# A change to a kernel

A Trainium2 kernel in Tile. Each change is traced through the code before it is run; then its result is given, and at the end why.

## The inputs

From the reference program:

~~~python
D_MODEL = 2048
BATCH = 1
SEQ = 256
DEPTH = 2
GRID_W = 64
CTX_LEN = 256
EXPAND = 2
D_INNER = EXPAND * D_MODEL
A_WIDTH = D_INNER // 2
H_A = 8
DV_A = A_WIDTH // H_A
DK_A = DV_A // 2
QK_WIDTH = H_A * DK_A
B_WIDTH = D_INNER - A_WIDTH
G_B = 8
GB_DIM = B_WIDTH // G_B
EVEN_IN = 2 * QK_WIDTH + 2 * A_WIDTH + 2 * B_WIDTH
C_WIDTH = D_INNER
ODD_IN = 4 * C_WIDTH
CONV_W = 3
CHUNK = 128
ROPE_BASE = 10000.0
EPS = 1e-6
N_EVEN = (DEPTH + 1) // 2
N_ODD = DEPTH // 2
kernel_name = "hybrid_retnet_fnet_shortconv_prefix_dit"
_drawn_inputs = setup_inputs
def setup_inputs(seed: int = 0) -> dict:
    key = jax.random.key(seed)
    ks = jax.random.split(key, 15)
    def nrm(k, shape, scale):
        return jax.random.normal(k, shape, jnp.float32) * scale
    base = jnp.asarray(np.log(-np.log1p(-2.0 ** (-5.0 - np.arange(H_A)))), jnp.float32)
    return {
        'x': nrm(ks[0], (BATCH, SEQ, D_MODEL), 1.0),
        'c': nrm(ks[1], (BATCH, D_MODEL), 1.0),
        'ctx': nrm(ks[2], (BATCH, CTX_LEN, D_MODEL), 1.0),
        'c_ctx': nrm(ks[3], (D_MODEL,), 1.0),
        'ada_w': nrm(ks[4], (DEPTH, D_MODEL, 3 * D_MODEL), 0.5 * D_MODEL ** -0.5),
        'ada_b': nrm(ks[5], (DEPTH, 3 * D_MODEL), 0.02),
        'norm_w': 1.0 + nrm(ks[6], (DEPTH, D_MODEL), 0.02),
        'ev_w_in': nrm(ks[7], (N_EVEN, D_MODEL, EVEN_IN), D_MODEL ** -0.5),
        'ret_decay_logit': base[None, None, :] + nrm(ks[8], (N_EVEN, 2, H_A), 0.1),
        'fno_w': nrm(ks[9], (N_EVEN, G_B, GB_DIM, GB_DIM), GB_DIM ** -0.5),
        'ev_w_out': nrm(ks[10], (N_EVEN, D_INNER, D_MODEL), D_INNER ** -0.5),
        'od_w_in': nrm(ks[11], (N_ODD, D_MODEL, ODD_IN), D_MODEL ** -0.5),
        'conv_w': nrm(ks[12], (N_ODD, CONV_W, C_WIDTH), CONV_W ** -0.5),
        'od_w_out': nrm(ks[13], (N_ODD, C_WIDTH, D_MODEL), C_WIDTH ** -0.5),
        'final_norm_w': 1.0 + nrm(ks[14], (D_MODEL,), 0.02),
    }
def setup_inputs(seed=0):
    import zlib
    import numpy as np
    out = dict(_drawn_inputs(seed))
    spreads = {}
    factors = {'norm_w': 4.967, 'final_norm_w': 2.785}
    for name, (base, spread) in spreads.items():
        noise = np.random.default_rng([zlib.crc32(name.encode()), seed]).standard_normal(out[name].shape)
        drawn = base * np.exp(spread * noise) if base else spread * noise
        out[name] = __import__('jax').numpy.asarray(drawn.astype(out[name].dtype))
    for name, factor in factors.items():
        out[name] = (out[name] * factor).astype(out[name].dtype)
    return out
~~~

## The kernel

This version passes the check below. Parts that the changes do not touch are left out, as marked.

~~~python
from contextlib import ExitStack
import numpy as np
import concourse.bass as bass
from concourse import mybir
F32 = mybir.dt.float32
F32R = mybir.dt.float32r
AF = mybir.ActivationFunctionType
ALU = mybir.AluOpType
AX = mybir.AxisListType
D = 2048
T = 256
H = 8
DK = 128
P = 128
EPS = 1e-6
C_C, C_CC, C_AB0, C_NW0, C_ABG, C_NW1, C_FNW, C_LOG, C_CV, C_SEL = 0, 16, 32, 64, 80, 144, 160, 176, 192, 288
N_COLS = 290
K_D, K_CK, K_SK, K_CQ, K_SQ = 0, 512, 768, 1024, 1280
N_CST = 1536
def body(tc, a, out):
    nc = tc.nc
    es = ExitStack()
    with es:
        const = es.enter_context(tc.tile_pool(name="const", bufs=1))
        acts = es.enter_context(tc.tile_pool(name="acts", bufs=1))
        wp = es.enter_context(tc.tile_pool(name="wp", bufs=3))
        pp = es.enter_context(tc.tile_pool(name="pp", bufs=3, space=bass.MemoryType.PSUM))
        ap = es.enter_context(tc.tile_pool(name="ap", bufs=2, space=bass.MemoryType.PSUM))
        def psum(name):
            return pp.tile([P, 2, 512], F32, tag="ps", name=name)
        def bank(name):
            return ap.tile([P, 512], F32, tag="bk", name=name)
        def act_tile(tag, name):
            return acts.tile([P, 2, 512], F32R, tag=tag, name=name)
        def mm(o, l, r, start, stop):
            nc.tensor.matmul(o, l, r, start=start, stop=stop, skip_group_check=True)
        def sub(o, x, hi):
            nc.vector.tensor_tensor(o, x, hi.bitcast(F32), op=ALU.subtract)
        def mul(o, x, y):
            nc.vector.tensor_tensor(o, x, y, op=ALU.mult)
        def add(o, x, y):
            nc.vector.tensor_tensor(o, x, y, op=ALU.add)
        def dif(o, x, y):
            nc.vector.tensor_tensor(o, x, y, op=ALU.subtract)
        cols = const.tile([P, N_COLS], F32, name="cols")
        nc.sync.dma_start(cols[:], a["cols"])
        ones = const.tile([P, P], F32, name="ones")
        nc.vector.memset(ones[:], 1.0)
        eps = const.tile([P, 1], F32, name="eps")
        nc.vector.memset(eps[:], EPS)
        gv = const.tile([P, 64], F32, name="gv")
        mods = const.tile([P, 64], F32, name="mods")
        lg = const.tile([P, 48], F32, name="lg")
        sc32 = const.tile([P, 16, 32], F32, name="sc32")
        def load_raw(src):
            raw = wp.tile([P, 2048], F32, tag="raw", name="raw")
            nc.sync.dma_start(raw[:], src)
            return raw
        def split_w(raw, spare=None):
            parts = []
            for pc in range(4):
                sl = raw[:, pc * 512:(pc + 1) * 512]
                if spare and pc == 3:
                    hi, lo = spare()
                else:
                    hi = wp.tile([P, 512], F32R, tag="whi", bufs=6, name="whi")
                    lo = wp.tile([P, 512], F32R, tag="wlo", bufs=6, name="wlo")
                nc.scalar.copy(hi[:], sl)
                sub(lo[:], sl, hi[:])
                parts.append((hi, lo))
            return parts
        tasks, stages = [], []
        turn = [0]
        quiet = [False]
        often = [True]
        def bg():
            if quiet[0]:
                return
            turn[0] ^= 1
            if tasks and (turn[0] or often[0]):
                tasks.pop(0)()
        def hook():
            if stages:
                f = stages.pop(0)
                if f is not None:
                    f()
        def group_t(wd, i0, nkt, streams):
            ps = [psum("gT") for _ in streams]
            for kt in range(nkt):
                raw = load_raw(wd[i0 + kt])
                bg()
                for pc, (hi, lo) in enumerate(split_w(raw)):
                    for k2 in range(2):
                        kc = kt * 8 + pc * 2 + k2
                        fst, lst = kc == 0, kc == nkt * 8 - 1
                        for t, st in zip(ps, streams):
                            x = st[kc // 2]
                            for m in range(2):
                                c0 = k2 * 256 + m * 128
                                mm(t[:, m, :], hi[:, c0:c0 + 128], x[:, kc % 2, :], fst, False)
                                mm(t[:, m, 0:256], lo[:, c0:c0 + 128], x[:, kc % 2, 0:256], False, lst)
                    if pc % 2:
                        hook()
            return ps
# ... lines 105 to 120 left out
        def group_n(wd, i0, streams):
            ps = [psum("gN") for _ in streams]
            for kt in range(4):
                raw = load_raw(wd[i0 + kt])
                bg()
                for pc, (hi, lo) in enumerate(split_w(raw)):
                    kc = kt * 4 + pc
                    fst, lst = kc == 0, kc == 15
                    for t, st in zip(ps, streams):
                        x = st[kc // 2]
                        for m in range(2):
                            xh = x[:, kc % 2, m * 128:m * 128 + 128]
                            xl = x[:, kc % 2, 256 + m * 128:256 + m * 128 + 128]
                            mm(t[:, m, :], xh, hi[:], fst, False)
                            mm(t[:, m, :], xl, hi[:], False, False)
                            mm(t[:, m, :], xh, lo[:], False, lst)
                    if pc % 2:
                        hook()
            return ps
        def lr(pool, t, name="t2", bufs=5, ring=5):
            r = pool.tile([P, 2, 256], F32, tag="t2", bufs=ring, name="lr_r")
            nc.scalar.copy(r[:], t[:, :, 256:512])
            s = pool.tile([P, 2, 256], F32, tag=name, bufs=bufs, name=name)
            add(s[:], t[:, :, 0:256], r[:])
            return s
        def rstd_bc(pool, ps_sum, n):
            r = pool.tile([P, 256], F32, tag="rstd", bufs=2, name="rstd")
            nc.scalar.activation(r[:], ps_sum, AF.Sqrt, bias=eps[:], scale=1.0 / n)
            nc.vector.reciprocal(r[:], r[:])
            return r
        def modulate(pool, dst, x, col, shift, rs):
            t = pool.tile([P, 256], F32, tag="modt", bufs=3, name="modt")
            nc.vector.scalar_tensor_tensor(t[:], x, col, rs[:], op0=ALU.mult, op1=ALU.mult)
            nc.scalar.activation(dst[:, 0:256], t[:], AF.Identity, bias=shift)
            nc.vector.scalar_tensor_tensor(dst[:, 256:512], t[:], shift, dst[:, 0:256].bitcast(F32),
                                           op0=ALU.add, op1=ALU.subtract)
        def split_act(dst, y):
            nc.scalar.copy(dst[:, :, 0:256], y)
            sub(dst[:, :, 256:512], y, dst[:, :, 0:256])
        hx = [act_tile(f"hx{e}", f"hx{e}") for e in range(8)]
        hc = [act_tile(f"c{e}", f"hc{e}") for e in range(8)]
        r_es = ExitStack()
        rp = r_es.enter_context(tc.tile_pool(name="ret", bufs=1))
        xT = [acts.tile([P, 4, 256], F32, tag=f"a{q}", name=f"xT{q}") for q in range(4)]
        cT = [acts.tile([P, 4, 256], F32, tag=f"a{4 + q}", name=f"cT{q}") for q in range(4)]
        def load_x(tiles, src):
            for q in range(4):
                nc.sync.dma_start(tiles[q][:], src[:, q * 4:q * 4 + 4, :])
        def load_ada(e):
            got = []
            for kq in range(4):
                src = a["ada0"][e * 4 + kq]
                if kq % 2:
                    raw = (rp.tile([P, 2048], F32, tag="v", bufs=1, name="raw") if kq == 1
                           else wp.tile([P, 2048], F32, tag="scb", bufs=1, name="raw"))
                    nc.sync.dma_start(raw[:], src)
                else:
                    raw = load_raw(src)
                got.append(raw)
            return got
        def norm_sums(tiles, rs, ps):
            acc = rp.tile([P, 4, 256], F32, tag="m4", bufs=2, name="nacc")
            for q in range(4):
# ... lines 184 to 186 left out
                sq = rp.tile([P, 4, 256], F32, tag="m4", bufs=2, name="sq4")
# ... lines 188 to 194 left out
        scol = const.tile([P, 32], F32, name="scol")
# ... lines 196 to 199 left out
        rs_x = rp.tile([P, 256], F32, tag="rstd", bufs=2, name="rs_x")
        rs_c = rp.tile([P, 256], F32, tag="rstd", bufs=2, name="rs_c")
# ... lines 202 to 204 left out
        gp, pq = bank("gemv"), bank("pq")
        def gemv(raw, kq):
            for t in range(4):
                mm(gp[32 * t:32 * t + 32, :], sc32[:, kq * 4 + t, :], raw[:, t * 512:t * 512 + 512], kq == 0, kq == 3)
        def gather():
            gs = rp.tile([P, 512], F32, tag="cst", name="gs")
            nc.vector.tensor_copy(gs[:], gp[:])
            return gs
        def modulation(e, gs):
            for n in range(4):
                mm(gp[:, 2 * n:2 * n + 2], gs[:, n * 128:n * 128 + 128], cols[:, C_SEL:C_SEL + 2], True, True)
            md = rp.tile([P, 4, 2], F32, tag="md", bufs=2, name="md")
            add(md[:, 0:2, :], gp[:, 0:4].rearrange("p (n s) -> p n s", s=2),
                cols[:, C_AB0 + 2 * e:C_AB0 + 2 * e + 2].unsqueeze(2).to_broadcast([P, 2, 2]))
            add(md[:, 2:4, :], gp[:, 4:8].rearrange("p (n s) -> p n s", s=2),
                cols[:, C_AB0 + 16 + 2 * e:C_AB0 + 18 + 2 * e].unsqueeze(2).to_broadcast([P, 2, 2]))
            mul(md[:, 0:2, :], md[:, 0:2, :],
                cols[:, C_NW0 + 2 * e:C_NW0 + 2 * e + 2].unsqueeze(2).to_broadcast([P, 2, 2]))
            return md
        def mod_stream(e, md, s):
            dst, src, rs = ((hx, xT, rs_x), (hc, cT, rs_c))[s]
            for k2 in range(2):
                kc = 2 * e + k2
                modulate(rp, dst[e][:, k2, :], src[kc // 4][:, kc % 4, :], md[:, k2, s:s + 1],
                         md[:, 2 + k2, s:s + 1], rs)
        def main_k(e, k2, w):
            hi, lo = w
            kc = 2 * e + k2
            for x, blocks in ((hx[e], kq_x), (hc[e], k_c)):
                xh, xl = x[:, k2, 0:256], x[:, k2, 256:512]
                for c0, t, m in blocks:
                    o = t[:, m * 256:m * 256 + 256]
                    mm(o, hi[:, c0:c0 + 128], xh, kc == 0 and m == 0, False)
                    mm(o, hi[:, c0:c0 + 128], xl, False, False)
                    mm(o, lo[:, c0:c0 + 128], xh, False, kc == 15)
        def main_v(e, k2, w):
            hi, lo = w
            kc = 2 * e + k2
            for x, t in ((hx[e], pvx), (hc[e], pvc)):
                for m in range(2):
                    xh, xl = x[:, k2, m * 128:m * 128 + 128], x[:, k2, 256 + m * 128:256 + m * 128 + 128]
                    mm(t[:, m, :], xh, hi[:], kc == 0, False)
                    mm(t[:, m, :], xl, hi[:], False, False)
                    mm(t[:, m, :], xh, lo[:], False, kc == 15)
        kq_x = [(0, pk[:, 0, :], 0), (128, pk[:, 0, :], 1), (256, pq, 0), (384, pq, 1)]
        k_c = [(0, pk[:, 1, :], 0), (128, pk[:, 1, :], 1)]
        def prepare(e, raws):
            for kq in range(4):
                gemv(raws[kq], kq)
            return modulation(e, gather())
        def spare():
            return (rp.tile([P, 512], F32R, tag="sga", bufs=2, name="whi"),
                    rp.tile([P, 512], F32R, tag="ot", bufs=2, name="wlo"))
# ... lines 258 to 291 left out
        cst = rp.tile([P, N_CST], F32, tag="cst", name="cst")
        nc.sync.dma_start(cst[:], a["cst"])
        scb = wp.tile([P, 2048], F32, tag="scb", bufs=1, name="scb")
        nc.sync.dma_start(scb[:], a["cb"])
        nc.scalar.activation(scb[:], scb[:], AF.Silu)
        def mk_task(j):
            def f():
                raw = load_raw(a["adaT"][j])
                nc.vector.tensor_tensor_reduce(out=raw[:], in0=raw[:], in1=scb[:], scale=1.0, scalar=0.0,
                                               op0=ALU.mult, op1=ALU.add, accum_out=gv[:, j:j + 1])
            return f
# ... lines 303 to 307 left out
        def masks(h):
            m = rp.tile([P, 4, 256], F32, tag="m4", bufs=2, name="mask")
            t1 = rp.tile([P, 512], F32, tag="t2", bufs=5, name="mt")
            t2 = rp.tile([P, 512], F32, tag="t2", bufs=5, name="mt")
# ... lines 312 to 321 left out
        def rope(t, tag, cc, ss):
            sw = rp.tile([P, 2, 256], F32, tag="t2", bufs=5, name="sw")
            nc.scalar.copy(sw[0:64, :, :], t[64:128, :, :])
            nc.scalar.copy(sw[64:128, :, :], t[0:64, :, :])
            o = rp.tile([P, 2, 256], F32, tag=tag, bufs=1, name=tag)
            mul(o[:], t, cst[:, cc:cc + 256].unsqueeze(1).to_broadcast([P, 2, 256]))
            mul(sw[:], sw[:], cst[:, ss:ss + 256].unsqueeze(1).to_broadcast([P, 2, 256]))
            add(o[:], o[:], sw[:])
            return o
        def retention(hh, m, q, k, kc, v):
            got = {}
            def scores():
                for j2, src in enumerate((k, kc)):
                    S = bank("S")
                    for jc in range(2):
                        mm(S[:, jc * 256:jc * 256 + 256], src[:, hh, jc * 128:jc * 128 + 128], q[:, hh, :], True, True)
                    mx = m[:, 2 * j2:2 * j2 + 2, :].rearrange("p a b -> p (a b)")
                    mul(mx, S[:], mx)
            def values():
                o = got["o"] = bank("o")
                vv = v()
                for e in range(2):
                    for jc in range(4):
                        mm(o[:, e * 256:e * 256 + 256], vv[:, jc, hh * 256 + e * 128:hh * 256 + e * 128 + 128],
                           m[:, jc, :], jc == 0, jc == 3)
                sq = got["sq"] = rp.tile([P, 2, 256], F32, tag="t2", bufs=5, name="sq")
                nc.scalar.square(sq[:], o[:].rearrange("p (e t) -> p e t", e=2))
                add(sq[:, 0, :], sq[:, 0, :], sq[:, 1, :])
            def norm():
                ps = bank("ss")
                mm(ps[:, 0:256], ones[:], got["sq"][:, 0, :], True, True)
                rs = rstd_bc(rp, ps[:, 0:256], 256)
                t = got["t"] = rp.tile([P, 2, 256], F32, tag="ot", bufs=2, name="ot")
                mul(t[:], got["o"][:].rearrange("p (e t) -> p e t", e=2), rs[:].unsqueeze(1).to_broadcast([P, 2, 256]))
            return scores, values, norm, got
        def silu_lr(pool, t, tag, nb=2):
            s = lr(pool, t)
            g = pool.tile([P, 2, 256], F32, tag=tag, bufs=nb, name=tag)
            nc.scalar.activation(g[:], s[:], AF.Silu)
            return g
        hf = [None] * 8
        xd = const.tile([P, 16], F32, name="xd")
        def fold_x(e):
            s = rp.tile([P, 2, 256], F32, tag="t2", bufs=5, name="hs")
            add(s[:], hx[e][:, :, 0:256].bitcast(F32), hx[e][:, :, 256:512].bitcast(F32))
            eo = rp.tile([P, 2, 256], F32, tag="t2", bufs=5, name="eo")
            add(eo[:, :, 1:128], s[:, :, 1:128], s[:, :, 255:128:-1])
            dif(eo[:, :, 129:256], s[:, :, 1:128], s[:, :, 255:128:-1])
            add(eo[:, :, 0:1], s[:, :, 0:1], s[:, :, 128:129])
            dif(eo[:, :, 128:129], s[:, :, 0:1], s[:, :, 128:129])
            hf[e] = act_tile(f"c{e}", f"hf{e}")
            split_act(hf[e], eo[:])
            nc.vector.tensor_scalar(xd[:, 2 * e:2 * e + 2].unsqueeze(2), eo[:, :, 128:129], 2.0, None, op0=ALU.mult)
        w0 = a["w0"]
        iw = [0]
        yA = [None] * 8
        for pr in range(4):
            mk = [masks(2 * pr), masks(2 * pr + 1)]
            vbox = []
            def keys():
                tk, tkc = group_t(w0, iw[0], 2, [hx, hc])
                iw[0] += 2
                return rope(lr(rp, tk)[:], "k", K_CK, K_SK), lr(rp, tkc, "kc", 1)
            def queries():
                tq, = group_t(w0, iw[0], 2, [hx])
                iw[0] += 2
                return rope(lr(rp, tq)[:], "q", K_CQ, K_SQ)
            def values():
                pv = group_n(w0, iw[0], [hx, hc])
                iw[0] += 4
                return pv
            def keep(pv):
                v = rp.tile([P, 4, 512], F32, tag="v", bufs=1, name="v")
                vbox.append(v)
                nc.scalar.copy(v[:, 0:2, :], pv[0][:])
                nc.scalar.copy(v[:, 2:4, :], pv[1][:])
            def heads():
                return [retention(hh, mk[hh], q, k, kc, lambda: vbox[0]) for hh in range(2)]
            if pr == 0:
                kc = rp.tile([P, 2, 256], F32, tag="kc", bufs=1, name="kc")
# ... lines 402 to 407 left out
            elif pr < 3:
# ... lines 409 to 411 left out
                stages += [None, h0[0], None, h1[0], None, None, None, None]
                stages += [None, h0[1], None, h0[2], None, h1[1], None, h1[2]]
                keep(values())
            else:
                quiet[0] = True
                k, kc = keys()
                keep(values())
                stages += [(lambda e=e: fold_x(e)) for e in range(4)]
                q = queries()
                h0, h1 = heads()
                stages += [h0[0], lambda: fold_x(4), h0[1], lambda: fold_x(5), h0[2], h1[0], lambda: fold_x(6), h1[1]]
            sga = []
            for hh in range(2):
                tg, = group_t(w0, iw[0], 2, [hx])
                iw[0] += 2
                sga.append(silu_lr(rp, tg, "sga"))
            if pr == 3:
                fold_x(7)
                h1[2]()
            for hh, hd in enumerate((h0, h1)):
                y = yA[2 * pr + hh] = act_tile(f"a{2 * pr + hh}", f"yA{2 * pr + hh}")
                t = hd[3]["t"]
                mul(t[:], t[:], sga[hh][:])
                split_act(y, t[:])
        r_es.close()
        f_es = ExitStack()
        fp = f_es.enter_context(tc.tile_pool(name="fou", bufs=1))
        def table(src, n, name):
            tr = fp.tile([P, 512], F32, tag="t2", bufs=4, name="tr")
            nc.sync.dma_start(tr[:, 0:n], src)
            hi = fp.tile([P, n], F32R, name=name + "h")
            lo = fp.tile([P, n], F32R, name=name + "l")
            nc.scalar.copy(hi[:], tr[:, 0:n])
            sub(lo[:], tr[:, 0:n], hi[:])
            return hi, lo
        th, tl = table(a["dft"][:, 0:512], 512, "t")
        nt = fp.tile([P, 256], F32R, name="nt")
        ntr = fp.tile([P, 512], F32, tag="t2", bufs=4, name="ntr")
        nc.sync.dma_start(ntr[:, 0:256], a["dft"][:, 512:768])
        nc.scalar.copy(nt[:], ntr[:, 0:256])
        ch, cl = table(a["dftc"], 512, "c")
        e0 = fp.tile([P, P], F32, name="e0")
        nc.vector.memset(e0[:], 0.0)
        nc.vector.memset(e0[:, 0:1], 1.0)
        row0 = fp.tile([P, 1], F32, name="row0")
        nc.vector.memset(row0[:], 0.0)
        nc.vector.memset(row0[0:1, :], 1.0)
        mids = [fp.tile([P, 32], F32R, name=f"mid{i}") for i in range(4)]
        zero = fp.tile([P, 32], F32, name="zero")
        nc.vector.memset(zero[:], 0.0)
        for t in mids:
            nc.vector.tensor_copy(t[:], zero[:])
        wm = fp.tile([P, 16, 2, 8], F32, tag="t2", bufs=4, name="wm")
        nc.sync.dma_start(wm[:], a["w0m"])
        dm = fp.tile([P, 16, 8], F32, name="dm")
        dif(dm[:], wm[:, :, 0, :], wm[:, :, 1, :])
        dmh = fp.tile([P, 16, 8], F32R, name="dmh")
        dml = fp.tile([P, 16, 8], F32R, name="dml")
        nc.scalar.copy(dmh[:], dm[:])
        sub(dml[:], dm[:], dmh[:])
        umf = fp.tile([P, 16], F32, name="umf")
        umh = fp.tile([P, 16], F32R, name="umh")
        uml = fp.tile([P, 16], F32R, name="uml")
        ys = yA + [None] * 8
        def mm3(o, x, y, start, stop):
            mm(o, x[0], y[0], start, False)
            mm(o, x[1], y[0], False, False)
            mm(o, x[0], y[1], False, stop)
        def middle():
            pm = bank("pm")
            for kc in range(16):
                x = hf[kc // 2]
                mm3(pm[:, 0:8], (x[:, kc % 2, 0:128], x[:, kc % 2, 256:384]), (dmh[:, kc, :], dml[:, kc, :]),
                    kc == 0, kc == 15)
            pr = fp.tile([P, 16, 8], F32, tag="t2", bufs=4, name="pr")
            mul(pr[:], dm[:], xd[:].unsqueeze(2).to_broadcast([P, 16, 8]))
            cr = fp.tile([P, 8], F32, name="cr")
            nc.vector.tensor_reduce(cr[:], pr[:].rearrange("p k g -> p g k"), axis=AX.X, op=ALU.add)
            nc.vector.tensor_scalar(cr[:], cr[:], 0.5, None, op0=ALU.mult)
            mm(pm[:, 8:16], e0[:], cr[:], True, True)
            nc.scalar.copy(umf[:], pm[:, 0:16])
            nc.scalar.copy(umh[:], umf[:])
            sub(uml[:], umf[:], umh[:])
        class half:
            def __init__(self, hf):
                self.hf, self.pu, self.raws = hf, None, {}
            def fold(self, i):
                raw = load_raw(a["w0u"][self.hf * 8 + i])
                r = raw[:].rearrange("p (k s c) -> p k s c", k=2, s=2)
                ef = fp.tile([P, 2, 512], F32, tag="ef", name="ef")
                add(ef[:], r[:, :, 0, :], r[:, :, 1, :])
                dif(r[:, :, 0, :], r[:, :, 0, :], r[:, :, 1, :])
                if i == 0:
                    self.acc = fp.tile([P, 512], F32, tag="acc", name="uacc")
                self.raws[i] = (ef, r)
            def step(self, kc):
                if self.pu is None:
                    self.pu = psum("pu")
                    self.fold(0)
                i, k2 = kc // 2, kc % 2
                ef, r = self.raws[i]
                w = []
                for src in (ef[:, k2, :], r[:, k2, 0, :]):
                    hi = wp.tile([P, 512], F32R, tag="whi", bufs=6, name="whi")
                    lo = wp.tile([P, 512], F32R, tag="wlo", bufs=6, name="wlo")
                    nc.scalar.copy(hi[:], src)
                    sub(lo[:], src, hi[:])
                    w.append((hi[:], lo[:]))
                if kc == 0:
                    nc.vector.tensor_scalar(self.acc[:], r[:, k2, 1, :], xd[:, 0:1], None, op0=ALU.mult)
                else:
                    nc.vector.scalar_tensor_tensor(self.acc[:], r[:, k2, 1, :], xd[:, kc:kc + 1], self.acc[:],
                                                   op0=ALU.mult, op1=ALU.add)
                x = hf[kc // 2]
                for s in range(2):
                    c0 = s * 128
                    mm3(self.pu[:, s, :], (x[:, k2, c0:c0 + 128], x[:, k2, 256 + c0:384 + c0]), w[s], kc == 0,
                        kc == 15 and s == 0)
                if k2 and i < 7:
                    self.fold(i + 1)
                if kc == 15:
                    mm(self.pu[:, 1, :], e0[:], self.acc[:], False, True)
                    self.h = fp.tile([P, 2, 512], F32R, tag="uh", name="uh")
                    self.l = fp.tile([P, 2, 512], F32R, tag="ul", name="ul")
                    nc.scalar.copy(self.h[:], self.pu[:])
                    sub(self.l[:], self.pu[:], self.h[:])
                    for t in (self.h, self.l):
                        t0 = t[:, 1, :].rearrange("p (g c) -> p g c", g=4)[:, :, 0:1]
                        nc.vector.tensor_scalar(t0, t0.bitcast(F32), row0[:], None, op0=ALU.mult)
        def fourier(g, u):
            got = {}
            j = (g % 4) * 128
            def split_bank(ps, name):
                hi = fp.tile([P, 2, 256], F32R, tag=name + "h", name=name + "h")
                lo = fp.tile([P, 2, 256], F32R, tag=name + "l", name=name + "l")
                p2 = ps[:].rearrange("p (a c) -> p a c", a=2)
                nc.scalar.copy(hi[:], p2)
                sub(lo[:], p2, hi[:])
                return hi, lo
            def tables():
                wr = fp.tile([P, 512], F32, tag="t2", bufs=4, name="wr")
                nc.sync.dma_start(wr[:], a["fno"][g].rearrange("p a c -> p (a c)"))
                wgh = wp.tile([P, 512], F32R, tag="whi", bufs=6, name="wgh")
                wgl = wp.tile([P, 512], F32R, tag="wlo", bufs=6, name="wgl")
                nc.scalar.copy(wgh[:], wr[:])
                sub(wgl[:], wr[:], wgh[:])
                pz = bank("pz")
                for r in range(2):
                    for c2 in range(2):
                        c0 = c2 * 256 + r * 128
                        mm3(pz[:, r * 256:r * 256 + 256], (ch[:, c0:c0 + 128], cl[:, c0:c0 + 128]),
                            (wgh[:, c2 * 256:c2 * 256 + 256], wgl[:, c2 * 256:c2 * 256 + 256]), c2 == 0, c2 == 1)
                got["z"] = split_bank(pz, "z")
            def tokens():
                for t, src in zip(mids, (umh[:, g:g + 1], uml[:, g:g + 1], umh[:, 8 + g:9 + g], uml[:, 8 + g:9 + g])):
                    nc.vector.tensor_copy(t[:, 0:1], src.bitcast(F32))
                mh, ml, kh, kl = (t[:] for t in mids)
                eh, el = u.h[:, 0, j:j + 128], u.l[:, 0, j:j + 128]
                oh, ol = u.h[:, 1, j:j + 128], u.l[:, 1, j:j + 128]
                pP = bank("pP")
                po = pP[:, 0:256]
                mm3(po, (eh, el), (th[:, 0:256], tl[:, 0:256]), True, False)
                mm(po, oh, nt[:], False, False)
                mm(po, ol, nt[:], False, True)
                po, p0 = pP[:, 256:512], pP[0:32, 256:512]
                mm3(po, (oh, ol), (th[:, 256:512], tl[:, 256:512]), True, False)
                mm3(p0, (mh, ml), (th[:, 0:256], tl[:, 0:256]), False, False)
                mm(p0, kh, nt[:], False, False)
                mm(p0, kl, nt[:], False, True)
                got["p"] = split_bank(pP, "p")
            def product():
                (zh, zl), (ph, pl) = got["z"], got["p"]
                py = got["y"] = bank("py")
                for d in range(2):
                    for r in range(2):
                        mm3(py[:, d * 256:d * 256 + 256], [t[:, r, d * 128:d * 128 + 128] for t in (zh, zl)],
                            (ph[:, r, :], pl[:, r, :]), r == 0, r == 1)
            def gate():
                y = fp.tile([P, 2, 256], F32, tag="t2", bufs=4, name="yf")
                mul(y[:], got["y"][:].rearrange("p (d t) -> p d t", d=2), sgb[g][:])
                ys[8 + g] = act_tile(f"hx{g}", f"yB{g}")
                split_act(ys[8 + g], y[:])
            return tables, tokens, product, gate
        sgb = [None] * 8
        def gate_unfold(g):
            tg, = group_t(a["w0g"], 2 * g, 2, [hf])
            s = lr(fp, tg, bufs=4, ring=4)
            n = fp.tile([P, 2, 256], F32, tag="t2", bufs=4, name="un")
            add(n[:, :, 0:128], s[:, :, 0:128], s[:, :, 128:256])
            dif(n[:, :, 128:129], s[:, :, 0:1], s[:, :, 128:129])
            dif(n[:, :, 129:256], s[:, :, 127:0:-1], s[:, :, 255:128:-1])
            sgb[g] = fp.tile([P, 2, 256], F32, tag="sgb", bufs=4, name="sgb")
            nc.scalar.activation(sgb[g][:], n[:], AF.Silu, scale=0.5)
        u0, u1 = half(0), half(1)
        gs = [fourier(g, u0 if g < 4 else u1) for g in range(8)]
        def both(*fs):
            def f():
                for x in fs:
                    x()
            return f
        stages += [(lambda kc=kc: u0.step(kc)) for kc in range(16)]
        for g in range(4):
            gate_unfold(g)
        stages += [both(lambda kc=kc: u1.step(kc), *((middle,) if kc == 0 else ()), gs[kc // 4][kc % 4])
                   for kc in range(16)]
        for g in range(4, 8):
            gate_unfold(g)
        g4, g5, g6, g7 = gs[4:]
        g4[0]()
        g4[1]()
        stages += [both(g4[2], g5[0], g5[1]), both(g4[3], g5[2], g6[0], g6[1]), both(g5[3], g6[2], g7[0], g7[1]),
                   both(g6[3], g7[2]), g7[3]]
        quiet[0] = often[0] = False
        t_out, = group_t(a["w0o"], 0, 4, [ys])
        f_es.close()
        def finish_mods(first, last):
            while len(tasks) > 64 - last:
                tasks.pop(0)()
            add(mods[:, first:last], gv[:, first:last], cols[:, C_ABG + first:C_ABG + last])
        finish_mods(0, 16)
        l1 = es.enter_context(tc.tile_pool(name="l1", bufs=1))
        x1 = [l1.tile([P, 2, 256], F32, name=f"x1_{b}") for b in range(8)]
        def project(wd, xs, gcol, xin, acc, first=None, post=None):
            def res(b, m, v, src):
                nc.vector.scalar_tensor_tensor(x1[b][:, m, :], v, mods[:, gcol + 2 * b + m:gcol + 2 * b + m + 1],
                                               src[:, m, :], op0=ALU.mult, op1=ALU.add)
            tot = None
            for b in range(8):
                src = xin(b)
                quiet[0] = b >= 6
                if b < 7:
# ... lines 643 to 648 left out
                    else:
                        sq = l1.tile([P, 2, 256], F32, tag="t2", bufs=5, name="sq")
# ... lines 651 to 655 left out
                else:
# ... lines 657 to 660 left out
                    warm = l1.tile([P, 1], F32, tag="warm", name="warm")
                    nc.scalar.activation(warm[:], acc[:, 0, 0:1], AF.Sqrt)
                    sq = l1.tile([P, 2, 256], F32, tag="t2", bufs=5, name="sq")
# ... lines 664 to 668 left out
        def reload(b):
            xr = l1.tile([P, 2, 256], F32, tag="t2", bufs=5, name="xr")
            nc.sync.dma_start(xr[:], a["xT"][:, 2 * b:2 * b + 2, :])
            return xr
        acc0 = l1.tile([P, 2, 256], F32, tag="acc", name="acc0")
# ... lines 674 to 677 left out
        h1 = [act_tile(f"c{e}", f"h1_{e}") for e in range(8)]
        for kc in range(16):
# ... lines 680 to 683 left out
        for b in range(16):
# ... lines 685 to 689 left out
            cv = l1.tile([P, 2, 256], F32, tag="cv", bufs=2, name="cv")
# ... lines 691 to 709 left out
        acc1 = l1.tile([P, 2, 256], F32, tag="acc", name="acc1")
        rs2 = project(a["w1o"], y1, 48, lambda b: x1[b], acc1, post=C_FNW)
        for b in range(8):
            o = l1.tile([P, 2, 256], F32, tag="t2", bufs=5, name="fo")
# ... lines 714 to 720 left out
def _tile_t(w):
    k = w.shape[0] // 1024
    return w.reshape(k, 8, P, 256).transpose(0, 2, 1, 3).reshape(k, P, 2048)
def _tile_n(w):
    return w.reshape(4, 4, P, 512).transpose(0, 2, 1, 3).reshape(4, P, 2048)
def _col(v):
    return v.reshape(-1, P).T
# ... lines 728 to 753 left out
    for pr in range(4):
# ... lines 755 to 769 left out
    a["w0g"] = np.concatenate([_tile_t(w0[:, gbo + 256 * g:gbo + 256 * g + 256]) for g in range(8)])
# ... lines 771 to 773 left out
        for part in (1, 2, 0, 3):
# ... lines 775 to 801 left out
def kernel(**inputs):
# ... lines 803 to 807 left out
    aps = {n: nc.dram_tensor(n, v.shape, F32, kind="ExternalInput").ap() for n, v in arrays.items()}
    out = nc.dram_tensor("out", (P, 16, T), F32, kind="ExternalOutput").ap()
# ... lines 810 to 815 left out
~~~

## The check

Each version is built for the chip and then run in the instruction-level simulator with its race detector on. The run must end, and the outputs must be finite and agree with the reference within bounds. A version can fail by a data race, a semaphore race, a deadlock, NaN or inf, wrong values, a read of memory that it has not written, or a refusal by the build. The simulator fills memory that was never written with NaN and refuses most reads of bytes that still belong to an earlier tile. Tile gives a tile its slot at its first write; tiles of one tag take their slots in the order in which the code first writes them, while other ready work may be reordered; a deadlock over slots is found when the kernel is built. The race detector takes semaphore waits and drains, with what follows from them, as order. Queue order serves between TensorE's matmuls and transposes, except in the row-tile case below; on another engine it does not order a compute instruction's write after an earlier compute instruction's read, whatever the distance. It also counts as data races, when nothing orders them, two engines on one PSUM bank and 32-partition quadrant, reads included; two matmuls from different row tiles of one tiling mode into one bank and quadrant; and two Pool instructions in which different Q7 cores both read or both write the same 16 partitions, the cores being counted from each operand's start partition. A wait on an engine's compute instruction covers its earlier compute instructions. Most reads of SBUF or PSUM bytes last written under another tensor's name are refused, padding included.

## Change 1, to the kernel above

~~~diff
--- before.py
+++ after.py
@@ -56,18 +56,26 @@
             raw = wp.tile([P, 2048], F32, tag="raw", name="raw")
             nc.sync.dma_start(raw[:], src)
             return raw
+        def wide():
+            return (wp.tile([P, 1024], F32R, tag="whi", bufs=3, name="whi"),
+                    wp.tile([P, 1024], F32R, tag="wlo", bufs=3, name="wlo"))
+        def part(pair, c0, n=512):
+            return pair[0][:, c0:c0 + n], pair[1][:, c0:c0 + n]
+        def cut(x, hi, lo):
+            nc.scalar.copy(hi, x)
+            sub(lo, x, hi)
         def split_w(raw, spare=None):
             parts = []
-            for pc in range(4):
-                sl = raw[:, pc * 512:(pc + 1) * 512]
-                if spare and pc == 3:
-                    hi, lo = spare()
+            for c0 in (0, 1024):
+                w = wide()
+                q = [part(w, 0), part(w, 512)]
+                if spare and c0:
+                    q[1] = tuple(t[:] for t in spare())
+                    for i in range(2):
+                        cut(raw[:, c0 + 512 * i:c0 + 512 * i + 512], *q[i])
                 else:
-                    hi = wp.tile([P, 512], F32R, tag="whi", bufs=6, name="whi")
-                    lo = wp.tile([P, 512], F32R, tag="wlo", bufs=6, name="wlo")
-                nc.scalar.copy(hi[:], sl)
-                sub(lo[:], sl, hi[:])
-                parts.append((hi, lo))
+                    cut(raw[:, c0:c0 + 1024], w[0][:], w[1][:])
+                parts += q
             return parts
         tasks, stages = [], []
         turn = [0]
@@ -131,9 +139,9 @@
                         for m in range(2):
                             xh = x[:, kc % 2, m * 128:m * 128 + 128]
                             xl = x[:, kc % 2, 256 + m * 128:256 + m * 128 + 128]
-                            mm(t[:, m, :], xh, hi[:], fst, False)
-                            mm(t[:, m, :], xl, hi[:], False, False)
-                            mm(t[:, m, :], xh, lo[:], False, lst)
+                            mm(t[:, m, :], xh, hi, fst, False)
+                            mm(t[:, m, :], xl, hi, False, False)
+                            mm(t[:, m, :], xh, lo, False, lst)
                     if pc % 2:
                         hook()
             return ps
@@ -243,9 +251,9 @@
             for x, t in ((hx[e], pvx), (hc[e], pvc)):
                 for m in range(2):
                     xh, xl = x[:, k2, m * 128:m * 128 + 128], x[:, k2, 256 + m * 128:256 + m * 128 + 128]
-                    mm(t[:, m, :], xh, hi[:], kc == 0, False)
-                    mm(t[:, m, :], xl, hi[:], False, False)
-                    mm(t[:, m, :], xh, lo[:], False, kc == 15)
+                    mm(t[:, m, :], xh, hi, kc == 0, False)
+                    mm(t[:, m, :], xl, hi, False, False)
+                    mm(t[:, m, :], xh, lo, False, kc == 15)
         kq_x = [(0, pk[:, 0, :], 0), (128, pk[:, 0, :], 1), (256, pq, 0), (384, pq, 1)]
         k_c = [(0, pk[:, 1, :], 0), (128, pk[:, 1, :], 1)]
         def prepare(e, raws):
@@ -360,18 +368,17 @@
             nc.scalar.activation(g[:], s[:], AF.Silu)
             return g
         hf = [None] * 8
-        xd = const.tile([P, 16], F32, name="xd")
-        def fold_x(e):
-            s = rp.tile([P, 2, 256], F32, tag="t2", bufs=5, name="hs")
+        def fold_x(pool, e):
+            nb = 5 if pool is rp else 4
+            s = pool.tile([P, 2, 256], F32, tag="t2", bufs=nb, name="hs")
             add(s[:], hx[e][:, :, 0:256].bitcast(F32), hx[e][:, :, 256:512].bitcast(F32))
-            eo = rp.tile([P, 2, 256], F32, tag="t2", bufs=5, name="eo")
+            eo = pool.tile([P, 2, 256], F32, tag="t2", bufs=nb, name="eo")
             add(eo[:, :, 1:128], s[:, :, 1:128], s[:, :, 255:128:-1])
             dif(eo[:, :, 129:256], s[:, :, 1:128], s[:, :, 255:128:-1])
             add(eo[:, :, 0:1], s[:, :, 0:1], s[:, :, 128:129])
             dif(eo[:, :, 128:129], s[:, :, 0:1], s[:, :, 128:129])
             hf[e] = act_tile(f"c{e}", f"hf{e}")
             split_act(hf[e], eo[:])
-            nc.vector.tensor_scalar(xd[:, 2 * e:2 * e + 2].unsqueeze(2), eo[:, :, 128:129], 2.0, None, op0=ALU.mult)
         w0 = a["w0"]
         iw = [0]
         yA = [None] * 8
@@ -416,17 +423,16 @@
                 quiet[0] = True
                 k, kc = keys()
                 keep(values())
-                stages += [(lambda e=e: fold_x(e)) for e in range(4)]
+                stages += [None, lambda: fold_x(rp, 0), None, lambda: fold_x(rp, 1)]
                 q = queries()
                 h0, h1 = heads()
-                stages += [h0[0], lambda: fold_x(4), h0[1], lambda: fold_x(5), h0[2], h1[0], lambda: fold_x(6), h1[1]]
+                stages += [h0[0], None, h0[1], h1[0], h0[2], lambda: fold_x(rp, 2), h1[1], None]
             sga = []
             for hh in range(2):
                 tg, = group_t(w0, iw[0], 2, [hx])
                 iw[0] += 2
                 sga.append(silu_lr(rp, tg, "sga"))
             if pr == 3:
-                fold_x(7)
                 h1[2]()
             for hh, hd in enumerate((h0, h1)):
                 y = yA[2 * pr + hh] = act_tile(f"a{2 * pr + hh}", f"yA{2 * pr + hh}")
@@ -450,17 +456,21 @@
         nc.sync.dma_start(ntr[:, 0:256], a["dft"][:, 512:768])
         nc.scalar.copy(nt[:], ntr[:, 0:256])
         ch, cl = table(a["dftc"], 512, "c")
-        e0 = fp.tile([P, P], F32, name="e0")
+        e0 = fp.tile([P, 32], F32, name="e0")
         nc.vector.memset(e0[:], 0.0)
         nc.vector.memset(e0[:, 0:1], 1.0)
-        row0 = fp.tile([P, 1], F32, name="row0")
-        nc.vector.memset(row0[:], 0.0)
-        nc.vector.memset(row0[0:1, :], 1.0)
-        mids = [fp.tile([P, 32], F32R, name=f"mid{i}") for i in range(4)]
-        zero = fp.tile([P, 32], F32, name="zero")
+        rest = fp.tile([P, 1], F32, name="rest")
+        nc.vector.memset(rest[:], 1.0)
+        nc.vector.memset(rest[0:1, :], 0.0)
+        sd = fp.tile([P, 16, 32], F32R, name="sd")
+        zero = fp.tile([P, 512], F32, tag="t2", bufs=4, name="zero")
         nc.vector.memset(zero[:], 0.0)
-        for t in mids:
-            nc.vector.tensor_copy(t[:], zero[:])
+        nc.vector.tensor_copy(sd[:], zero[:].rearrange("p (k c) -> p k c", k=16))
+        def ends(e):
+            nc.vector.tensor_copy(sd[:, 2 * e:2 * e + 2, 0:1], hf[e][:, :, 128:129].bitcast(F32))
+            nc.vector.tensor_copy(sd[:, 2 * e:2 * e + 2, 1:2], hf[e][:, :, 384:385].bitcast(F32))
+        for e in range(3):
+            ends(e)
         wm = fp.tile([P, 16, 2, 8], F32, tag="t2", bufs=4, name="wm")
         nc.sync.dma_start(wm[:], a["w0m"])
         dm = fp.tile([P, 16, 8], F32, name="dm")
@@ -470,8 +480,11 @@
         nc.scalar.copy(dmh[:], dm[:])
         sub(dml[:], dm[:], dmh[:])
         umf = fp.tile([P, 16], F32, name="umf")
+        nc.vector.memset(umf[:], 0.0)
         umh = fp.tile([P, 16], F32R, name="umh")
         uml = fp.tile([P, 16], F32R, name="uml")
+        zero4 = fp.tile([P, 4], F32, name="zero4")
+        nc.vector.memset(zero4[:], 0.0)
         ys = yA + [None] * 8
         def mm3(o, x, y, start, stop):
             mm(o, x[0], y[0], start, False)
@@ -483,61 +496,60 @@
                 x = hf[kc // 2]
                 mm3(pm[:, 0:8], (x[:, kc % 2, 0:128], x[:, kc % 2, 256:384]), (dmh[:, kc, :], dml[:, kc, :]),
                     kc == 0, kc == 15)
+            dx = fp.tile([P, 16, 1], F32, name="dx")
+            add(dx[:], sd[:, :, 0:1].bitcast(F32), sd[:, :, 1:2].bitcast(F32))
             pr = fp.tile([P, 16, 8], F32, tag="t2", bufs=4, name="pr")
-            mul(pr[:], dm[:], xd[:].unsqueeze(2).to_broadcast([P, 16, 8]))
+            mul(pr[:], dm[:], dx[:].to_broadcast([P, 16, 8]))
             cr = fp.tile([P, 8], F32, name="cr")
             nc.vector.tensor_reduce(cr[:], pr[:].rearrange("p k g -> p g k"), axis=AX.X, op=ALU.add)
-            nc.vector.tensor_scalar(cr[:], cr[:], 0.5, None, op0=ALU.mult)
-            mm(pm[:, 8:16], e0[:], cr[:], True, True)
-            nc.scalar.copy(umf[:], pm[:, 0:16])
+            mm(pm[0:32, 8:16], e0[:], cr[:], True, True)
+            nc.scalar.copy(umf[:, 0:8], pm[:, 0:8])
+            nc.scalar.copy(umf[0:32, 8:16], pm[0:32, 8:16])
             nc.scalar.copy(umh[:], umf[:])
             sub(uml[:], umf[:], umh[:])
         class half:
             def __init__(self, hf):
-                self.hf, self.pu, self.raws = hf, None, {}
-            def fold(self, i):
-                raw = load_raw(a["w0u"][self.hf * 8 + i])
-                r = raw[:].rearrange("p (k s c) -> p k s c", k=2, s=2)
-                ef = fp.tile([P, 2, 512], F32, tag="ef", name="ef")
-                add(ef[:], r[:, :, 0, :], r[:, :, 1, :])
-                dif(r[:, :, 0, :], r[:, :, 0, :], r[:, :, 1, :])
-                if i == 0:
-                    self.acc = fp.tile([P, 512], F32, tag="acc", name="uacc")
-                self.raws[i] = (ef, r)
+                self.hf, self.pu = hf, None
+            def fold(self, kc):
+                if kc % 2 == 0:
+                    self.raw = load_raw(a["w0u"][self.hf * 8 + kc // 2])
+                r = self.raw[:].rearrange("p (k s c) -> p k s c", k=2, s=2)[:, kc % 2, :, :]
+                w = wide()
+                x = fp.tile([P, 1024], F32, tag="ef", name="ef")
+                add(x[:, 0:512], r[:, 0, :], r[:, 1, :])
+                dif(x[:, 512:1024], r[:, 0, :], r[:, 1, :])
+                cut(x[:], w[0][:], w[1][:])
+                self.w = part(w, 0), part(w, 512)
             def step(self, kc):
                 if self.pu is None:
-                    self.pu = psum("pu")
+                    self.pu, self.pd = psum("pu"), bank("pd")
                     self.fold(0)
-                i, k2 = kc // 2, kc % 2
-                ef, r = self.raws[i]
-                w = []
-                for src in (ef[:, k2, :], r[:, k2, 0, :]):
-                    hi = wp.tile([P, 512], F32R, tag="whi", bufs=6, name="whi")
-                    lo = wp.tile([P, 512], F32R, tag="wlo", bufs=6, name="wlo")
-                    nc.scalar.copy(hi[:], src)
-                    sub(lo[:], src, hi[:])
-                    w.append((hi[:], lo[:]))
-                if kc == 0:
-                    nc.vector.tensor_scalar(self.acc[:], r[:, k2, 1, :], xd[:, 0:1], None, op0=ALU.mult)
-                else:
-                    nc.vector.scalar_tensor_tensor(self.acc[:], r[:, k2, 1, :], xd[:, kc:kc + 1], self.acc[:],
-                                                   op0=ALU.mult, op1=ALU.add)
+                k2, w = kc % 2, self.w
                 x = hf[kc // 2]
                 for s in range(2):
                     c0 = s * 128
-                    mm3(self.pu[:, s, :], (x[:, k2, c0:c0 + 128], x[:, k2, 256 + c0:384 + c0]), w[s], kc == 0,
-                        kc == 15 and s == 0)
-                if k2 and i < 7:
-                    self.fold(i + 1)
-                if kc == 15:
-                    mm(self.pu[:, 1, :], e0[:], self.acc[:], False, True)
-                    self.h = fp.tile([P, 2, 512], F32R, tag="uh", name="uh")
-                    self.l = fp.tile([P, 2, 512], F32R, tag="ul", name="ul")
-                    nc.scalar.copy(self.h[:], self.pu[:])
-                    sub(self.l[:], self.pu[:], self.h[:])
-                    for t in (self.h, self.l):
-                        t0 = t[:, 1, :].rearrange("p (g c) -> p g c", g=4)[:, :, 0:1]
-                        nc.vector.tensor_scalar(t0, t0.bitcast(F32), row0[:], None, op0=ALU.mult)
+                    mm3(self.pu[:, s, :], (x[:, k2, c0:c0 + 128], x[:, k2, 256 + c0:384 + c0]), w[s], kc == 0, kc == 15)
+                mm(self.pd[0:32, :], sd[:, kc, :], w[0][0], kc == 0, False)
+                mm(self.pd[0:32, :], sd[:, kc, :], w[0][1], False, kc == 15)
+                if kc < 15:
+                    self.fold(kc + 1)
+                else:
+                    self.finish()
+            def finish(self):
+                ds = fp.tile([P, 512], F32, tag="t2", bufs=4, name="ds")
+                nc.scalar.copy(ds[0:32, :], self.pd[0:32, :])
+                mm(self.pd[0:32, :], e0[0:32, :], ds[0:32, :], True, True)
+                h = self.h = fp.tile([P, 2, 512], F32R, tag="uh", name="uh")
+                l = self.l = fp.tile([P, 2, 512], F32R, tag="ul", name="ul")
+                p = self.pu
+                cut(p[:, 0, :], h[:, 0, :], l[:, 0, :])
+                nc.scalar.activation(h[:, 1, :], p[:, 1, :], AF.Copy, scale=rest[:])
+                nc.vector.scalar_tensor_tensor(l[:, 1, :], p[:, 1, :], rest[:], h[:, 1, :].bitcast(F32),
+                                               op0=ALU.mult, op1=ALU.subtract)
+                for t in (h, l):
+                    t0 = t[:, 1, :].rearrange("p (g c) -> p g c", g=4)[:, :, 0:1]
+                    nc.vector.tensor_copy(t0, zero4[:].unsqueeze(2))
+                cut(self.pd[0:1, :], h[0:1, 1, :], l[0:1, 1, :])
         def fourier(g, u):
             got = {}
             j = (g % 4) * 128
@@ -548,13 +560,12 @@
                 nc.scalar.copy(hi[:], p2)
                 sub(lo[:], p2, hi[:])
                 return hi, lo
+            def load():
+                wr = got["wr"] = fp.tile([P, 512], F32, tag="wr", bufs=1, name="wr")
+                nc.sync.dma_start(wr[:], a["fno"][g].rearrange("p a c -> p (a c)"))
             def tables():
-                wr = fp.tile([P, 512], F32, tag="t2", bufs=4, name="wr")
-                nc.sync.dma_start(wr[:], a["fno"][g].rearrange("p a c -> p (a c)"))
-                wgh = wp.tile([P, 512], F32R, tag="whi", bufs=6, name="wgh")
-                wgl = wp.tile([P, 512], F32R, tag="wlo", bufs=6, name="wgl")
-                nc.scalar.copy(wgh[:], wr[:])
-                sub(wgl[:], wr[:], wgh[:])
+                wgh, wgl = part(wide(), 0)
+                cut(got["wr"][:], wgh, wgl)
                 pz = bank("pz")
                 for r in range(2):
                     for c2 in range(2):
@@ -563,9 +574,7 @@
                             (wgh[:, c2 * 256:c2 * 256 + 256], wgl[:, c2 * 256:c2 * 256 + 256]), c2 == 0, c2 == 1)
                 got["z"] = split_bank(pz, "z")
             def tokens():
-                for t, src in zip(mids, (umh[:, g:g + 1], uml[:, g:g + 1], umh[:, 8 + g:9 + g], uml[:, 8 + g:9 + g])):
-                    nc.vector.tensor_copy(t[:, 0:1], src.bitcast(F32))
-                mh, ml, kh, kl = (t[:] for t in mids)
+                mh, ml, kh, kl = umh[:, g:g + 1], uml[:, g:g + 1], umh[:, 8 + g:9 + g], uml[:, 8 + g:9 + g]
                 eh, el = u.h[:, 0, j:j + 128], u.l[:, 0, j:j + 128]
                 oh, ol = u.h[:, 1, j:j + 128], u.l[:, 1, j:j + 128]
                 pP = bank("pP")
@@ -573,7 +582,7 @@
                 mm3(po, (eh, el), (th[:, 0:256], tl[:, 0:256]), True, False)
                 mm(po, oh, nt[:], False, False)
                 mm(po, ol, nt[:], False, True)
-                po, p0 = pP[:, 256:512], pP[0:32, 256:512]
+                po, p0 = pP[:, 256:512], pP[0:1, 256:512]
                 mm3(po, (oh, ol), (th[:, 256:512], tl[:, 256:512]), True, False)
                 mm3(p0, (mh, ml), (th[:, 0:256], tl[:, 0:256]), False, False)
                 mm(p0, kh, nt[:], False, False)
@@ -591,16 +600,19 @@
                 mul(y[:], got["y"][:].rearrange("p (d t) -> p d t", d=2), sgb[g][:])
                 ys[8 + g] = act_tile(f"hx{g}", f"yB{g}")
                 split_act(ys[8 + g], y[:])
-            return tables, tokens, product, gate
+            return load, tables, tokens, product, gate
         sgb = [None] * 8
-        def gate_unfold(g):
-            tg, = group_t(a["w0g"], 2 * g, 2, [hf])
+        def gate_of(g):
+            tg, = group_t(a["w0g"], 2 * g, 2, [hx if g < 4 else hf])
             s = lr(fp, tg, bufs=4, ring=4)
+            sgb[g] = fp.tile([P, 2, 256], F32, tag="sgb", bufs=4, name="sgb")
+            if g < 4:
+                nc.scalar.activation(sgb[g][:], s[:], AF.Silu)
+                return
             n = fp.tile([P, 2, 256], F32, tag="t2", bufs=4, name="un")
             add(n[:, :, 0:128], s[:, :, 0:128], s[:, :, 128:256])
             dif(n[:, :, 128:129], s[:, :, 0:1], s[:, :, 128:129])
             dif(n[:, :, 129:256], s[:, :, 127:0:-1], s[:, :, 255:128:-1])
-            sgb[g] = fp.tile([P, 2, 256], F32, tag="sgb", bufs=4, name="sgb")
             nc.scalar.activation(sgb[g][:], n[:], AF.Silu, scale=0.5)
         u0, u1 = half(0), half(1)
         gs = [fourier(g, u0 if g < 4 else u1) for g in range(8)]
@@ -609,19 +621,28 @@
                 for x in fs:
                     x()
             return f
-        stages += [(lambda kc=kc: u0.step(kc)) for kc in range(16)]
+        def folds(kc):
+            def f():
+                if kc % 2 == 0 and kc < 10:
+                    fold_x(fp, 3 + kc // 2)
+                    ends(3 + kc // 2)
+            return f
+        stages += [both(lambda kc=kc: u0.step(kc), folds(kc)) for kc in range(15)]
+        stages += [both(lambda: u0.step(15), gs[0][0])]
         for g in range(4):
-            gate_unfold(g)
-        stages += [both(lambda kc=kc: u1.step(kc), *((middle,) if kc == 0 else ()), gs[kc // 4][kc % 4])
+            gate_of(g)
+        stages += [both(lambda kc=kc: u1.step(kc), *((middle,) if kc == 0 else ()), gs[kc // 4][kc % 4 + 1],
+                        *((gs[kc // 4 + 1][0],) if kc % 4 == 1 else ()))
                    for kc in range(16)]
         for g in range(4, 8):
-            gate_unfold(g)
+            gate_of(g)
         g4, g5, g6, g7 = gs[4:]
-        g4[0]()
         g4[1]()
-        stages += [both(g4[2], g5[0], g5[1]), both(g4[3], g5[2], g6[0], g6[1]), both(g5[3], g6[2], g7[0], g7[1]),
-                   both(g6[3], g7[2]), g7[3]]
-        quiet[0] = often[0] = False
+        g5[0]()
+        g4[2]()
+        stages += [both(g4[3], g5[1], g6[0], g5[2]), both(g4[4], g5[3], g6[1], g7[0], g6[2]),
+                   both(g5[4], g6[3], g7[1], g7[2]), both(g6[4], g7[3]), g7[4]]
+        quiet[0] = False
         t_out, = group_t(a["w0o"], 0, 4, [ys])
         f_es.close()
         def finish_mods(first, last):
~~~

### Trace

1. Hunks in diff order.
 - `wide`/`part`/`cut` and `split_w`: tags `whi`/`wlo` go from 6 slots of 512 to 3 of 1024.
 - `group_n`, `main_v`: `hi[:]` becomes `hi`.
 - `fold_x(pool, e)`: `t2` ring from either pool, and `xd` goes.
 - Last head pair: new stage order with folds 0 to 2 only.
 - Constants: `e0` [P,32], `rest`, `sd`, `ends`, `zero` under `t2`, `umf` memset, `zero4`.
 - `middle`: `dx`, and a 32-row matmul into `pm`.
 - `half`: `fold`, `step`, new bank `pd`, `finish`.
 - `fourier`: separate `load` with tag `wr`, one-column `umh`/`uml` operands, `p0` one row.
 - `gate_of`: g<4 from `hx`.
 - Stage lists are rebuilt, and `often` stays True.

2. Operands of `split_w`. `part` returns access patterns, which `hi[:, c0:c0 + 128]` in `group_t` and `main_k` slices again. `spare()` tiles become `t[:]`. With `spare`, the second half of that wide tile is neither written nor read. `group_d` and its calls are partly left out. An access pattern accepts both `hi[:]` and slicing, so no printed line breaks.

3. Do three wide slots suffice? A middle trip in `gate_of(1)`: `split_w` writes A and B while the pending fold F is live, making three. The hook after pc 1 comes when A's matmuls are emitted; `step` emits F's matmuls, then `self.fold(kc + 1)` writes a new tile into a freed slot. With `tables` in the same hook, live tiles are B, the new F and the `tables` tile: three, with A and the old F consumed by earlier TensorE instructions. First trip: `fold(0)` takes the third slot, and `fold(1)` follows F0's matmuls and A's. Last trip, kc 15: no fold. The build finds no cycle here.

4. Bank slots, tag `bk`, two. `pd` is held from kc 0 to `finish`. At u1 kc 0 the list is `pd`, `pm`, `pz`: `pm` is released after the copies to `umf`, then `pz` takes its slot. For group g, `pz`, `pP`, `py` come at kc%4 of 0, 1, 2, with `gate` at 3 before the next `tables`; one slot serves. u0's `pd` ends with `cut(self.pd[0:1, :], ...)`, before u1 begins. In the last head pair, `h1[0]` runs while `o` of head 0 is live: `S` takes the other slot, is read by `mul`, and the second `S` takes it again, then `ss`. Would round-robin slots cycle? In the passing code `pu` is held through several `gT` tiles of the three-slot `ps` tag, which round-robin would not survive, so a freed slot is reused. Closed.

5. When is `hf` written and read? `queries` has four hooks: folds 0 and 1. The two gate groups have eight: fold 2 is the sixth. Then folds 3 to 7 run after u0 steps 0, 2, 4, 6, 8. Step 6 is the first to read `hf[3]`, folded at 0; step 14 reads `hf[7]`, folded at 8. `ends` follows each fold, and `for e in range(3)` covers the rest, so `sd` column kc is filled before its step. Slots `c{e}` were `hc`, last read by `values()` in that pair. `hx` is read by `gate_of(0..3)`; `yB0` first replaces `hx0` at u1 kc 3. Nothing is read early.

6. Gate values. W^T applied to `hf`, unfolded with scale 0.5, equals W^T applied to `hx`; for g<4 the direct `Silu` without scale is the same number.

7. Row zero of the odd half. The old value was the odd sum plus the sum of `2*x128*r1`, and 2·r1 is (sum − difference), so it equals the sum of `x128` times the sum weights. The new `pd` multiplies `sd` columns 0 (hi) and 1 (lo) by `w[0]`, the sum part. `ds` copies 32 rows, rows 2 to 31 being zero from `sd`'s zeros; `e0[0:32, :]` has ones in column 0, so row 0 gets hi plus lo. `rest` clears row 0 of `pu`, `t0` is cleared everywhere, then row 0 is written whole from `pd`. The old `row0` step kept row 0 of those columns too. Equal.

8. `middle`: the old cr was halved because `xd` held twice the value; `dx` is hi plus lo undoubled. `e0` gives row 0 the partition sum, rows 1 to 31 zero, and the memset of `umf` gives rows 32 on. So `kh` times `nt` sums to one row as before.

9. PSUM rules. `pm[0:32, 8:16]` with start clears quadrant 0's bits after the 0:8 group closed; the Trainium skill's PSUM page says data stays, and nothing accumulates there later. `finish`'s K=32 matmul waits for the `ds` copy of `pd`, so it cannot overlap the K=128 ones, and it starts with True. `p0` with one row comes after a True matmul of the full columns, so bits are set and it adds.

10. Legality. `AF.Copy` with `scale=rest[:]` is a [P,1] pointer, which the skill's ScalarE page allows. The `scalar_tensor_tensor` into `l` has one PSUM tensor. `tensor_copy` into F32R from F32 was used by the old `mids`. Is a one-column F32R stationary operand refused? The old code padded to 32 columns; the Trainium skill does not say that one column is illegal, so this remains a residual risk.

11. `wr`, one slot: load 0 at u0 step 15, load g+1 at kc%4 of 1 after `tables` g; g5 after `g4[1]`, g6 after `g5[1]`, g7 after `g6[1]`. `z` and `p`: each `product` precedes the next `tables` and `tokens`. The output group needs `ys[15]` at kt 3; its stage is the fifth hook, in kt 2.

12. Space in bytes. const 4608, acts 98304, wp 57344, sum 160256. `fou`: 17408 (`t2`, tables, `nt`), `e0`/`rest`/`sd` 2208, `dm` set 1536, small ones 320, `ef`/`uh`/`ul` 12288, splits 8192, `wr` 2048, `sgb` 8192: 52192. The total is 212448 against 212992. The old `ret` phase, with `xd`, already reaches about 212608, so this is no new peak.

13. The riskiest new access is row 0 through `pd`; `mm(self.pd[0:32, :], e0[0:32, :], ds[0:32, :], True, True)` with the `ds` copy closes it. No fault stands; a refusal over the one-column operand or an unseen use of `split_w` is the remaining doubt. The forecast is a pass.

Verdict before the run: it passes the check (chance of passing: 77 in 100).

### Result

The version passed the check. It also gave the right result on a Trainium2 chip.

## Why change 1 passed

A near version was refused by the build:

~~~text
ValueError: Not enough space for pool "ret" with 51.0625 kb per partition, max_allocated=0 in MemoryType.SB. There was 43.34375 kb per partition left
  Pool allocated at kernel.py:171
  line 839, in kernel: body(tc, aps, out)
  line 23, in body: with es:
~~~

From that version to this one (the hunks that bear on the fault; 12 others are left out):

~~~diff
--- before.py
+++ after.py
@@ -58,6 +58,6 @@
             return raw
         def wide():
-            return (wp.tile([P, 1024], F32R, tag="whi", bufs=4, name="whi"),
-                    wp.tile([P, 1024], F32R, tag="wlo", bufs=4, name="wlo"))
+            return (wp.tile([P, 1024], F32R, tag="whi", bufs=3, name="whi"),
+                    wp.tile([P, 1024], F32R, tag="wlo", bufs=3, name="wlo"))
         def part(pair, c0, n=512):
             return pair[0][:, c0:c0 + n], pair[1][:, c0:c0 + n]
~~~

The tightest SBUF phase that can be counted from the printed lines is the one while pool "ret" is open, and `wide()` with `bufs=3` keeps it legal. Its two tags, `whi` and `wlo`, hold 3 × 4096 bytes each, 24576 together. The old six slots of 512 columns took the same 24576, so the wider tiles cost nothing.

The near version had `bufs=4` on both tags: 32768 bytes, 8 KiB more. The message gives 43.34375 kb left against 51.0625 kb wanted, a shortfall of 7.71875 kb. Taking the 8 KiB back leaves 51.34375 kb, so "ret" fits with 0.28125 kb, 288 bytes, to spare. One more wide slot on either tag alone would add 4 KiB and not fit. The rule is the message's: a pool must fit in what the open pools leave.

Three slots also suffice. In a trip, `split_w` makes two wide tiles while one tile of `fold` is pending. `step` emits that tile's matmuls before `self.fold(kc + 1)` writes a new one, and folding one kc at a time into `ef` keeps a single wide tile per fold.

The 12 other hunks are not printed, and the near version was refused by the build, so nothing of it was run.

The trace in hindsight. Step 12 decided the space question and step 3 the slots. Step 12's limit is off: "against 212992". The message's 44384 bytes left, plus 4608 + 98304 + 65536 of the near version, make 212832, provided the printed lines hold every const, acts and wp tile. The skill's SBUF page says only about 208 KiB. Its totals stand: 52192 for "fou", 212448 in all, so 384 bytes spare; the 212608 agrees with the message's 52288 plus the removed `xd`. Step 13 called the row through `pd` the riskiest access; the near run points to `wide()`.

The pass settles step 10's doubt over the one-column F32R operand, and step 13's over an unseen use of `split_w`. The `group_d` that step 2 names is in no printed line. Step 4's slot reuse was inferred from the passing code.

To carry over. When tiles are widened under a rotating tag, multiply slots by bytes for every pool open at the same time, and check the pool that opens last against the remainder; then check that the reduced slot count still covers the tiles live at once.
